# A change to a kernel

A Trainium2 kernel in raw Bass. Each change is traced through the code before it is run; then its result is given, and at the end why.

## The inputs

From the reference program:

~~~python
D_MODEL = 1024
BATCH = 1
SEQ = 512
DEPTH = 2
HEAD_DIM = 64
N_Q_HEADS = 8
N_KV_HEADS = 2
GQA_GROUP = N_Q_HEADS // N_KV_HEADS
WINDOW = 128
ROPE_THETA = 10000.0
RET_HEADS = 4
RET_QK_DIM = 128
RET_V_DIM = 2 * RET_QK_DIM
RET_CHUNK = 128
RET_THETA = 10000.0
D_FF = 4 * D_MODEL
EPS = 1e-6
ATT_Q = N_Q_HEADS * HEAD_DIM
ATT_KV = N_KV_HEADS * HEAD_DIM
RET_QK = RET_HEADS * RET_QK_DIM
RET_V = RET_HEADS * RET_V_DIM
SPLIT_SIZES = (ATT_Q, ATT_KV, ATT_KV, RET_QK, RET_QK, RET_V, RET_V, D_MODEL, D_MODEL)
W_IN = sum(SPLIT_SIZES)
SPLIT_POINTS = tuple(int(v) for v in np.cumsum(SPLIT_SIZES)[:-1])
CHUNK = 64
Q_BLOCK = 128
ATT_HEADS = 8
ATT_HEAD_DIM = 64
IDX_HEADS = 8
IDX_DIM = 64
TOPK_MAX = 256
ROPE_THETA_2 = 500000.0
ROPE_FRACTION_DIV = 4
GLA_HEADS = 4
GLA_DK = 128
GLA_DV = 256
GLA_GATE_RANK = 16
GLA_TAU = 16.0
D_FF_2 = 2816
CONV_WIDTH = 3
LN_EPS = 1e-5
DN_ALPHA = (2.0 * DEPTH) ** 0.25
DN_BETA = (8.0 * DEPTH) ** -0.25
IDXQ_WIDTH = IDX_HEADS * IDX_DIM
def setup_inputs(seed=0):
    out = dict(first_inputs(seed))
    for name, value in second_inputs(seed + 1).items():
        if name != "x":
            out[name + "_2"] = value
    return out
def setup_inputs(seed=0):
    import zlib
    import numpy as np
    out = dict(_drawn_inputs(seed))
    spreads = {}
    factors = {'sinks': 6.766,
     'gla_b_gate_2': 4.4,
     'gla_norm_g_2': 8.0,
     'b_mix_out_2': 2.699,
     'conv_b_2': 6.002}
    for name, (base, spread) in spreads.items():
        noise = np.random.default_rng([zlib.crc32(name.encode()), seed]).standard_normal(out[name].shape)
        drawn = base * np.exp(spread * noise) if base else spread * noise
        out[name] = __import__('jax').numpy.asarray(drawn.astype(out[name].dtype))
    for name, factor in factors.items():
        out[name] = (out[name] * factor).astype(out[name].dtype)
    return out
~~~

## The kernel

This version passes the check below. Parts that the changes do not touch are left out, as marked.

~~~python
from contextlib import ExitStack
import numpy as np
import concourse.bass as bass
from concourse import mybir
F32 = mybir.dt.float32
F32R = mybir.dt.float32r
I32 = mybir.dt.int32
ALU = mybir.AluOpType
ACT = mybir.ActivationFunctionType
AX = mybir.AxisListType.X
P = 128
D = 1024
S = 512
DEPTH = 2
KD = D // P
# ... lines 16 to 30 left out
DN_ALPHA = (2.0 * DEPTH) ** 0.25
ROPE_ORDER = np.r_[0:16, 32:48, 16:32, 48:64]
NPA = 33 + 4 * FF1_GROUPS
# ... lines 34 to 39 stand in the diff
def _cols(w, n=256):
    return [_panel(w[:, c:c + n]) for c in range(0, w.shape[1], n)]
def _stream(i):
    out = []
    for l in range(DEPTH):
        w = i["w_in"][l]
        q, k, v, rq, rk, rv, rg, ga, gb = np.split(w, [512, 640, 768, 1280, 1792, 2816, 3840, 4864], axis=1)
# ... lines 47 to 50 left out
        out += [qp[0], _panel(np.concatenate([k, v], 1)), qp[1]] + _cols(rq) + _cols(rk) + _cols(ga)
# ... lines 52 to 61 left out
    for l in range(DEPTH):
# ... lines 63 to 108 left out
CW = 1796
# ... lines 110 to 147 left out
class Steps:
    def __init__(self, eng, name, sem, marks, sems):
        self.eng, self.name, self.sem, self.marks, self.sems = eng, name, sem, marks, sems
        self.n = 0
    def after(self, *names, own=True):
        need = {}
        for name in names:
            if name is None or (name not in self.marks and not self.marks.get("complete")):
                continue
            who, n = self.marks[name]
            need[who] = max(need.get(who, 0), n)
        if own:
            need[self.name] = self.n
        for who, n in need.items():
            if n > 0:
                self.eng.wait_ge(self.sems[who], n)
    def done(self, instruction, *name):
        instruction.then_inc(self.sem, 1)
        self.n += 1
        if name:
            self.marks[name if len(name) > 1 else name[0]] = (self.name, self.n)
def program(nc, stream, x_in, consts_in, rot_in, vec_in, wgate_in, pos_in, out, marks):
    ctx = ExitStack()
    with ctx:
        def sb(name, shape, dt=F32):
            return ctx.enter_context(nc.sbuf_tensor(name, shape, dt))
        def sem(name):
            return ctx.enter_context(nc.semaphore(name))
        X = sb("x", [P, KD, S])
        XH, XL = sb("x_hi", [P, KD, S], F32R), sb("x_lo", [P, KD, S], F32R)
# ... lines 178 to 182 left out
        with nc.sbuf_tensor("arena", [P, 28, S], F32) as arena:
# ... lines 184 to 188 left out
        TMP = sb("tmp", [P, 4, S])
        CT = sb("ct", [P, CW])
        ROT = sb("rotary", [P, 2, S])
        VEC = sb("vec", [P, 2, VW])
        ST = sb("stats", [P, 108])
        WG = sb("w_gate", [P, S])
        PS = ctx.enter_context(nc.psum_tensor("ps", [P, 8, S], F32))
        raw_full = [sem("raw_full0"), sem("raw_full1")]
        hi_ready, lo_ready = sem("hi_ready"), sem("lo_ready")
        const_loaded, stored = sem("const_loaded"), sem("stored")
# ... lines 199 to 205 stand in the diff
        sems["up_read"] = up_read
        conv_begun, tap_added, gelu_done = sem("conv_begun"), sem("tap_added"), sem("gelu_done")
# ... lines 208 to 213 left out
        def const_dma(eng, dst, src, name):
            if n_consts[0]:
                eng.wait_ge(const_loaded, 16 * n_consts[0])
            eng.dma_start(dst, src).then_inc(const_loaded, 16)
            n_consts[0] += 1
            marks[name] = ("const", 16 * n_consts[0])
        def at_a(l):
            n = NPA * l
            return dict(q=n, kv=n + 1, rq=n + 3, rk=n + 5, ga=n + 7, rv0=n + 11, wa=n + 12, rv=n + 13, gb=n + 21, wb=n + 25,
                        wo=n + 29, ff=n + 33)
        def at_b(l):
            n = DEPTH * NPA + NPB * l
            return dict(iq=n, misc=n + 2, q=n + 3, k=n + 5, v=n + 7, ga=n + 9, gq=n + 13, gk=n + 15, wa=n + 17,
                        gv=n + 19, gb=n + 27, wb=n + 31, wo=n + 35, ff=n + 39)
        own_place = {at(l)["ff"] + p: p for at in (at_a, at_b) for l in range(DEPTH) for p in range(2)}
        own_place.update({at_b(l)["ff"] + 3 * FF2_GROUPS - 2 + p: p for l in range(DEPTH) for p in range(2)})
        own_place.update({at_b(l)["iq" if l == 0 else "misc"] + p: p for l in range(DEPTH) for p in range(2)})
# ... lines 231 to 237 left out
        def _(sp):
            sp.dma_start(RAW[:, 0, :], stream[0:1, :, :].rearrange("o p n -> p (o n)")).then_inc(raw_full[0], 16)
            for c in range(4):
# ... lines 241 to 247 stand in the diff
                    sp.wait_ge(lo_ready, 2 * i + s + 1)
                    sp.dma_start(RAW[:, s, :], stream[bass.ds(2 * i + s, 1), :, :].rearrange("o p n -> p (o n)"))\
                        .then_inc(raw_full[s], 16)
            for k in range(KD):
                sp.wait_ge(sems["act"], marks.get(("b", DEPTH - 1, "ln2_x", k), ("act", 1))[1])
                sp.dma_start(out.rearrange("(k p) s -> p k s", p=P)[:, k, :], X[:, k, :]).then_inc(stored, 16)
            sp.wait_ge(stored, 16 * KD)
        @block.gpsimd
        def _(pool):
# ... lines 257 to 273 left out
            for end in sorted(c for c, p in own_place.items() if p == 0) + [NPANELS]:
                if end > first:
                    with pool.Fori(0, (end - first) // 2) as i:
                        low_half(first, i, 0)
                        low_half(first, i, 1)
# ... lines 279 to 284 stand in the diff
            g1, g2 = FF1_GROUPS * DEPTH, FF2_GROUPS * l
            return 4 * (g1 + g2), 8 * (g1 + g2), 4 * g1 + 2 * g2
# ... lines 287 to 297 left out
        def pairs_a(l):
            out = []
            for i in range(16):
                n, j = i // 4, i % 4
                k0, nk = max(n - 1, 0), min(n + 1, 2)
# ... lines 303 to 309 stand in the diff
            out = []
            for i in range(16):
                b, j = i // 4, i % 4
                out.append(dict(nk=(b + 1) * P, part=b, q=AR[:, j, b * P:(b + 1) * P], k=AR[:, 4 + j, 0:(b + 1) * P],
                                v=lambda kb, j=j: AR[:, 14 + kb, 2 * j * 64:(2 * j + 2) * 64],
                                mask=mask_b(b), sink=None,
                                ready=[("b", l, "roped", 7)] + [("read", "b", l, "av", p, m) for p in range(2) for m in range(2)],
# ... lines 317 to 330 left out
        def steps_of(pairs, t):
            ends = [sum(step_sizes(t)[:i + 1]) for i in range(len(step_sizes(t)))]
            return [pairs[end - n:end] for end, n in zip(ends, step_sizes(t))]
# ... lines 334 to 341 left out
        def tiles_in(t, i):
            return sum(pieces(t)[:i + 2]) // 2 - sum(pieces(t)[:i + 1]) // 2
        def run(work, n=1):
            for _ in range(n):
                next(work, None)
# ... lines 347 to 371 left out
        def _(pe):
            T = Steps(pe, "pe", sems["pe"], marks, sems)
# ... lines 374 to 389 left out
            def gemm_tiles(n, kt, ms, xh, xl, ready, name, halves=False, columns=slice(0, S)):
                pe.wait_ge(lo_ready, n + 3)
                for m in range(ms):
                    b = next_bank(name(m))
                    T.after(bank_reader[b], own=False)
                    for k in range(kt):
                        if m == 0:
                            T.after(ready(k), own=False)
                        if halves and k == kt // 2:
                            yield
                        c = (k * ms + m) * P
                        mm = split_products(PS[:, b, columns], k, k == kt - 1, high(n)[:, c:c + P], low(n)[:, c:c + P],
                                            xh[:, k, columns], xl[:, k, columns])
                    T.done(mm, *name(m))
                    bank_reader[b] = ("read",) + name(m)
                    if m == ms - 1:
                        marks[("panel", n)] = marks[name(m)]
                    yield
# ... lines 408 to 459 left out
            def tok_tiles(n, ready, name, halves=False):
                s = n % 2
                pe.wait_ge(lo_ready, n + 3)
                for t in range(NB):
# ... lines 464 to 466 left out
                    for k in range(KD):
# ... lines 468 to 470 left out
                        xh, xl = XH[:, k, t * P:(t + 1) * P], XL[:, k, t * P:(t + 1) * P]
# ... lines 472 to 482 left out
            def tok_pair(n, name, ready, t, l):
                for p in range(2):
                    yield from tok_tiles(n + p, ready, lambda m: (t, l, name, p, m))
            def column_sums(src, kt, bank, ready, after, name):
                T.after(*after, own=False)
                for k in range(kt):
                    T.after(ready(k), own=False)
                    mm = pe.matmul(PS[:, bank, :], CT[:, 128:256], src(k), start=(k == 0), stop=(k == kt - 1))
                    T.done(mm, *name, k)
                marks[name] = marks[name + (kt - 1,)]
            def token_sums(acc, bank, ready, name):
                T.after(ready, bank_reader[bank], own=False)
# ... lines 495 to 500 stand in the diff
                    pe.matmul(PS[:, bank, 0:2 * P], CT[:, 128:256], CT[:, 0:256], start=True, stop=True)
            def token_columns(src, bank, n, first=True, last=True):
                for c in range(NB):
                    mm = pe.matmul(PS[:, bank, n * c:n * (c + 1)], src[:, c * P:(c + 1) * P], CT[:, 128:128 + n],
                                   start=first and c == 0, stop=last, skip_group_check=True)
                return mm
            def offset_sum(t, l, which, bank, ready):
                T.after(ready, bank_reader[bank], own=False)
                mm = pe.matmul(PS[:, bank, :], CT[:, 128:256], X[:, 0, :], start=True, stop=True)
                T.done(mm, t, l, which + "_c")
                bank_reader[bank] = (t, l, which + "_shifted", KD - 1)
            def layer_sums(t, l, which, bank):
# ... lines 513 to 523 left out
                spread(bank + 2, (t, l, which + "_minus_mean"), (t, l, which + "_mean"), 0)
                bank_reader[bank + 1] = (t, l, which + "_token_ms")
                bank_reader[bank + 2] = (t, l, which + "_centered", KD - 1)
# ... lines 527 to 529 left out
            def spread(bank, ready, name, column=104):
                T.after(ready, bank_reader[bank], own=False)
                for c in range(column, column + NB):
                    o = (c - column) * P
                    mm = pe.matmul(PS[:, bank, o:o + P], ST[:, c:c + 1].broadcast_to([P, P]), CT[:, 0:128],
                                   start=True, stop=True)
                T.done(mm, *name)
            def inverse_deviation(bank, t, l, which):
# ... lines 538 to 541 left out
                bank_reader[bank] = (t, l, which + "_root")
                keep_clock(bank + 1, 1)
# ... lines 544 to 551 stand in the diff
                    nk = steps[i][0]["nk"]
                    for u, U in enumerate(steps[i]):
                        for v in range(2):
                            h = slice(64 * v, 64 * v + 64)
                            if u == 0:
                                T.after(*U["ready"], (t, l, "s_read", i - 1) if i else bank_reader[4 + v], own=False)
                            mm = pe.matmul(PS[:, 4 + v, u * nk:(u + 1) * nk], U["q"][h], U["k"][h], start=True, stop=True)
                    T.done(mm, t, l, "s", i)
                def transposes(i):
                    w = len(steps[i]) * steps[i][0]["nk"]
                    T.after((t, l, "p", i), *[(t, l, "pt_read", i - 1)] if i else bank_reader[6:8], own=False)
                    for v in range(2):
                        for c in range(0, w, P):
                            mm = pe.transpose(PS[:, 6 + v, c:c + P], probs(i, w)[:, v, c:c + P], CT[:, 0:128])
                    T.done(mm, t, l, "pt", i)
                def outputs(i):
                    n = steps[i][0]["nk"] // P
                    T.after((t, l, "pt_read", i), (t, l, "o_read", i - 1) if i else bank_reader[2], own=False)
                    for u, U in enumerate(steps[i]):
# ... lines 571 to 623 left out
            def ffn(l, t, ff, groups, kt, base_t, base_d, base_h, h_ready, behind_panel=None, behind_tile=None):
# ... lines 625 to 754 left out
                else:
                    for b in range(4, 8):
                        bank_reader[b] = (t, l, "ffn_out")
                    for k in range(KD):
                        marks[(t, l, "ffn_out", k)] = ("down_added", done - 2 * (KD - 1 - k))
# ... lines 760 to 765 stand in the diff
                u_ready = lambda k: (t, l, "u_lo", k)
# ... lines 767 to 775 stand in the diff
                for _ in keys:
                    pass
                gemm_first(w["q"] + 2, KD, 2, XH, XL, u_ready, lambda m: (t, l, "q", 2 + m), lambda k: (t, l, "u_read", k))
                marks[(t, l, "u_read", KD - 1)] = marks[(t, l, "q", 3)]
                T.after(("read", t, l, "q", 5), bank_reader[6], own=False)
                for n in range(NB):
                    mm = pe.transpose(PS[:, 6, n * P:(n + 1) * P], AR[:, 18, n * P:(n + 1) * P], CT[:, 0:128])
                T.done(mm, t, l, "v_tok")
                def retention_tiles(p, halves=False):
                    return gemm_tiles(w["rq"] + p, KD, 2, XH, XL, h_ready, lambda m: (t, l, "rqk", 2 * p + m), halves)
                gemm_first(w["rq"], KD, 2, XH, XL, h_ready, lambda m: (t, l, "rqk", m), high_ready=lambda k: (t, l, "h_hi", k))
                bank_reader[6] = (t, l, "v_read")
                T.after("consts_a", own=False)
                def fillers():
                    for p in range(1, 4):
                        yield from retention_tiles(p, True)
# ... lines 792 to 798 stand in the diff
                    else:
                        gemm_first(w["wa"], 4, 4, YH, YL, lambda k: (t, l, "ao_lo", k), lambda m: (t, l, "wa", m),
# ... lines 801 to 803 left out
                def fillers():
                    for h in range(RET_HEADS):
                        yield from gemm_tiles(w["rv"] + 2 * h + 1, KD, 2, XH, XL, h_ready, lambda m: (t, l, "rg", h, m))
                        if h + 1 < RET_HEADS:
                            yield from tok_tiles(w["rv"] + 2 * h + 2, h_ready, lambda m: (t, l, "rv", h + 1, m))
                    yield from gates
# ... lines 810 to 812 left out
                fill = fillers()
                for h in range(RET_HEADS):
                    q, k, v = AR[:, 6 + h, :], AR[:, 10 + h, :], values_a(h).rearrange("p a (b e) -> p (a b) e", b=2)
                    run(fill)
# ... lines 817 to 821 left out
                    for c in range(NB):
                        mm = pe.transpose(PS[:, 5, c * P:(c + 1) * P], k[:, c * P:(c + 1) * P], CT[:, 0:128])
# ... lines 824 to 859 left out
            for l in range(DEPTH):
# ... lines 861 to 895 left out
                def fillers():
                    for p in range(3, 4):
                        yield from gemm_tiles(w["ga"] + p, KD, 2, XH, XL, h_ready, lambda m: (t, l, "ga", 2 * p + m), True)
                    for p in range(2):
                        yield from gemm_tiles(w["gq"] + p, KD, 2, XH, XL, h_ready, lambda m: (t, l, "gq", 2 * p + m), True)
                    for p in range(2):
                        yield from tok_tiles(w["gk"] + p, h_ready, lambda m: (t, l, "gk", p, m), True)
# ... lines 903 to 938 left out
                def fillers():
                    for h in range(GLA_HEADS):
                        if h + 1 < GLA_HEADS:
                            yield from tok_tiles(w["gv"] + 2 * h + 1, h_ready, lambda m: (t, l, "gv", h + 1, m))
                        yield from gemm_tiles(w["gv"] + min(2 * h + 2, 7), KD, 2, XH, XL, h_ready, lambda m: (t, l, "gr", h, m))
                    yield from gates
# ... lines 945 to 948 left out
                for h in range(GLA_HEADS):
# ... lines 950 to 954 left out
                    def kv(c):
# ... lines 956 to 994 left out
        def _(act):
            A = Steps(act, "act", sems["act"], marks, sems)
            def hi(c, k=0, i=0, used=None):
                if not k and c >= NPANELS:
                    return
                s = c % 2
                act.wait_ge(raw_full[s], 16 * (c // 2 + 1) + 8 * k * i)
                if used is not None:
                    act.wait_ge(*used)
                elif c >= 2 and c not in own_place:
                    act.wait_ge(*panel_used(c - 2))
                wh = WH[:, s, :] if k else high(c)
                for o in range(0, columns_used(c), 2 * S):
                    act.activation(wh[:, o:o + 2 * S], RAW[:, s, o:o + 2 * S], ACT.Copy)\
                       .then_inc(hi_ready, PANEL // columns_used(c))
            def panel_used(c):
                who, n = marks.get(("panel", c), ("pe", 1))
                return sems[who], n
# ... lines 1013 to 1016 left out
            def read(name, dst, func=ACT.Copy, *after, **kw):
                A.after(name, *after)
                A.done(act.activation(dst, bank_of(*name), func, **kw), *(("read",) + name))
            def split_hi(dst, src, after, name, own=True):
                A.after(*after, own=own)
                A.done(act.activation(dst, src, ACT.Copy), *name)
            def squares(src, kt, dst, ready, used, name):
                for k in range(kt):
                    A.after(ready(k), used(k))
                    A.done(act.activation(dst(k), src(k), ACT.Square), *name, k)
                    yield
            def norm_squares(t, l, which, x_ready):
                return squares(lambda k: X[:, k, :], KD, lambda k: TMP[:, k % 2, :], x_ready,
                               lambda k: (t, l, which + "_acc", max(k - 2, 1)) if k >= 2 else None, (t, l, which + "_sq"))
            def root(sums, n, eps, name, after):
# ... lines 1032 to 1038 stand in the diff
                    n, nk, c = len(steps[i]), steps[i][0]["nk"], 32 + 16 * (i % 2)
                    pr = probs(i, n * nk)
# ... lines 1041 to 1053 left out
                def read_transposes(i):
                    w = len(steps[i]) * steps[i][0]["nk"]
                    A.after((t, l, "pt", i), (t, l, "o", i - 2) if i >= 2 else None)
                    A.done(act.activation(probs_t(i, w), PS[:, 6:8, 0:w], ACT.Copy), t, l, "pt_read", i)
                def read_outputs(i):
                    n = len(steps[i])
                    A.after((t, l, "o", i))
                    A.done(act.activation(steps[i][0]["o"](n), PS[:, 2, 0:n * P].rearrange("p (u s) -> p u s", u=n), ACT.Copy),
# ... lines 1062 to 1068 stand in the diff
                        read_transposes(i)
                    if i:
# ... lines 1071 to 1073 left out
                    if i <= last:
                        run(fillers, tiles_in(t, i))
# ... lines 1076 to 1080 left out
                for _ in fillers:
# ... lines 1082 to 1092 left out
            def mixer_gemms(l, w, t, gates, squared=iter(())):
# ... lines 1094 to 1129 left out
            def ffn(l, t, ff, groups, kt, base_t, base_d, base_h, beside=iter(())):
# ... lines 1131 to 1156 left out
                def up(gc, gi, i):
# ... lines 1158 to 1160 left out
                    final = kt == 2 and gi == 0 and gc == groups - 1
                    for p in range(2):
# ... lines 1163 to 1195 left out
                        if kt == 4:
                            for m in range(2):
# ... lines 1198 to 1201 left out
                                act.activation(YH[:, 4 * buf + j, :], AR[:, 4 + j, :], ACT.Copy).then_inc(hid_hi, 1)
                    if kt == 2:
# ... lines 1204 to 1206 left out
                        for m in range(2):
                            if not (gi == 0 and gc < 2):
                                act.wait_ge(down_full, CREDIT + base_d + 8 * (g - 1))
                            act.activation(YH[:, 2 * buf + m, :], AR[:, 6 + m, :], ACT.Copy).then_inc(hid_hi, 1)
# ... lines 1211 to 1246 left out
            def token_root(bank, ready, name):
                A.after(ready)
                sums = PS[:, bank, 0:S:P] if name[0] == "f" else PS[:, bank, 0:NB]
                A.done(act.activation(ST[:, 100:104], sums, ACT.Sqrt, scale=1.0 / D, bias=ST[:, 96:97]), *name)
            def norm(t, l, which, squared, bank, second_panel, to_x=False):
                for _ in squared:
# ... lines 1253 to 1256 left out
                for k in range(KD):
                    if to_x and k == 4:
                        hi(second_panel + 1, used=panel_used(second_panel - 3))
                    src = X[:, k, :] if to_x else TMP[:, k % 2, :]
                    hn = ("b", 0, "x_hi", k) if to_x else (t, l, ("h_hi" if which == "n1" else "h2_hi"), k)
                    split_hi(XH[:, k, :], src, [(t, l, which + "_scaled", k)], hn, own=False)
            def entry(l):
                t = "a"
                x_ready = lambda k: ("x_in", k // 2) if l == 0 else (t, l - 1, "ffn_out", k)
                squared = norm_squares(t, l, "n1", x_ready)
                def stream_hi(k):
                    A.after(x_ready(k), "vec%d" % l)
# ... lines 1269 to 1284 stand in the diff
            marks["vec0"] = ("first_vec", 16)
            const_dma(act, CT[:, 0:256], consts_in[0, :, 0:256], "ident_ones")
# ... lines 1287 to 1289 left out
            entries = [entry(l) for l in range(DEPTH)]
            for l in range(DEPTH):
                w, t = at_a(l), "a"
# ... lines 1293 to 1299 stand in the diff
                    read((t, l, "q", m), AR[:, m, :])
                token_root(4, (t, l, "n1_ms"), (t, l, "n1_root"))
                hi(w["kv"] + 1)
# ... lines 1303 to 1309 stand in the diff
                    read((t, l, "q", m), AR[:, m, :])
                for n in range(NB):
                    A.after((t, l, "v_tok"), (t, l, "n1_inverse"))
# ... lines 1313 to 1319 stand in the diff
                def filler_reads():
                    for p in range(1, 4):
                        yield from retention_reads(p)
                    for p in range(4):
                        hi(w["ga"] + p + 1)
                        for m in range(2):
                            read((t, l, "ga", 2 * p + m), G[:, 2 * p + m, :], ACT.Sigmoid)
                            if (p, m) == (3, 1):
                                hi(w["wa"])
                            yield
                    for m in range(2):
                        read((t, l, "rv", 0, m), values_a(0)[:, m, :])
                        yield
                for _ in retention_reads(0):
                    pass
                if l == 0:
# ... lines 1336 to 1342 stand in the diff
                    const_dma(act, ROT[:, :, :], rot_in[0], ("rot", l + 1, 0))
                def rv_reads(h):
                    hi(w["rv"] + 2 * h + 1)
                    for m in range(2):
                        read((t, l, "rv", h, m), values_a(h)[:, m, :], ACT.Copy, (t, l, "ao_lo", 3),
# ... lines 1348 to 1362 left out
                for h in range(RET_HEADS + 1):
                    run(reads)
                    if h < RET_HEADS:
                        A.after((t, l, "rkt", h), (t, l, "kv", h - 1) if h else (t, l, "pt"))
# ... lines 1367 to 1385 left out
                squared = norm_squares(t, l, "n2", lambda k: ("read", t, l, "wo", k))
# ... lines 1387 to 1409 left out
            for l in range(DEPTH):
# ... lines 1411 to 1452 left out
                def filler_reads():
                    for p in range(3, 4):
                        yield from gate_a_reads(p)
                    for p in range(2):
                        hi(w["gq"] + p + 1)
                        for m in range(2):
                            read((t, l, "gq", 2 * p + m), YSCR[:, KD + 4 + 2 * p + m, :])
                            if (p, m) == (1, 1):
                                hi(w["gk"] + 1)
                            yield
                    for p in range(2):
                        for m in range(2):
                            tok_read("gk", p, m)
                            if (p, m) == (0, 1):
                                hi(w["wa"])
                            yield
# ... lines 1469 to 1492 left out
                def gv_reads(h):
                    hi(w["gv"] + max(2 * h, 1))
                    for m in range(2):
                        A.after((t, l, "gv_mean", h, m), (t, l, "g_out", h - 2, 7) if h >= 2 else None)
                        for c in range(2):
                            e, mean = slice(256 * c, 256 * c + 256), 4 * (h % 2) + 2 * m + c
# ... lines 1499 to 1502 left out
                def filler_reads():
                    for h in range(GLA_HEADS):
                        if h + 1 < GLA_HEADS:
                            yield from gv_reads(h + 1)
                        hi(w["gv"] + min(2 * h + 3, 8))
                        for m in range(2):
                            read((t, l, "gr", h, m), AR[:, 8 + 2 * (h % 2) + m, :], ACT.Silu,
                                 (t, l, "r_gated", h - 2, m) if h >= 2 else (t, l, "totals", 1))
                            yield
                    yield from gates
# ... lines 1513 to 1527 left out
                for h in range(GLA_HEADS + 1):
# ... lines 1529 to 1536 left out
                    run(reads)
                    if h < GLA_HEADS:
                        for e in range(2):
                            A.after((t, l, "g_out", h, 7), (t, l, "r_lo", 2 * h - 1) if h else None)
                            A.done(act.activation(AR[:, 18 + e, :], PS[:, 6 + e, :], ACT.Copy, scale=GLA_DK ** -0.5),
                                   t, l, "o_copied", h, e)
                        marks[(t, l, "o_out_read", h)] = ("act", A.n)
                        if h + 1 < GLA_HEADS:
                            run(reads)
                def layer_squares(which):
                    return squares(lambda k: X[:, k, :], KD, lambda k: square_of(which, k),
# ... lines 1548 to 1551 left out
                for which, gain in (("ln1", VB["ln1_g"]), ("ln2", VB["ln2_g"])):
                    if which == "ln2":
                        if l + 1 < DEPTH:
                            hi(at_b(l + 1)["iq"] + 1)
                        warm_root()
                        squaring = layer_squares("ln2")
                    for _ in squaring:
                        pass
# ... lines 1560 to 1565 stand in the diff
                            b = VEC[:, l % 2, gain + k + 8:gain + k + 9]
                            A.after((t, l, which + "_scaled", k), own=False)
                            A.done(act.activation(XH[:, k, :], X[:, k, :], ACT.Identity, bias=b), t, l, which + "_hi", k)
                            if which == "ln2":
                                marks[(t, l + 1, "x_hi", k)] = ("act", A.n)
                        j = k - 2
                        if j >= 0:
                            b = VEC[:, l % 2, gain + j + 8:gain + j + 9]
                            A.after((t, l, which + "_scaled", j), (t, l, which + "_split", j) if split else None, own=False)
                            if which == "ln1":
                                A.after((t, l, "ln1_b"), own=False)
                                A.done(act.activation(X[:, j, :], X[:, j, :], ACT.Identity, scale=DN_ALPHA,
                                                      bias=ST[:, 8 + j:9 + j]), t, l, "x2_scaled", j)
                            else:
                                A.done(act.activation(X[:, j, :], X[:, j, :], ACT.Identity, bias=b), t, l, "ln2_x", j)
                        if which == "ln2" and l + 1 < DEPTH and k in (3, KD + 1):
# ... lines 1582 to 1589 left out
        def _(dve):
            V = Steps(dve, "dve", sems["dve"], marks, sems)
# ... lines 1592 to 1597 stand in the diff
            def rope(x, swap, name, after, part=TMP[:, 2, :], columns=slice(0, S)):
                V.after(*after)
# ... lines 1600 to 1605 left out
                V.done(dve.tensor_tensor(x, x, part, ALU.add), *name)
# ... lines 1607 to 1609 left out
            def sums(src, ready, name):
                for k in range(1, KD - 1 if name[0] == "f" else KD):
                    a = src(0) if k == 1 else TMP[:, 2, :]
                    V.after(ready(0) if k == 1 else None, ready(k))
                    V.done(dve.tensor_tensor(TMP[:, 2, :], a, src(k), ALU.add), *name, k)
# ... lines 1615 to 1617 left out
            def shift(t, l, which, k):
                V.after((t, l, which + "_c"), (t, l, "x_scaled" if which == "ln1" else "x2_scaled", k), own=False)
                V.done(dve.scalar_tensor_tensor(X[:, k, :], PS[:, 4, :], -1.0 / P, X[:, k, :], ALU.mult, ALU.add),
# ... lines 1621 to 1675 left out
            def attention(pairs, l, t, beside):
# ... lines 1677 to 1792 left out
            def ffn(l, t, groups, kt, base_t, base_d, base_h, adding):
# ... lines 1794 to 1848 left out
                def down(gc, gi, i):
                    g = gc + gi * i
                    for m in range(8):
                        dve.wait_ge(down_full, CREDIT + base_d + 8 * g + m + 1)
                        dve.wait_ge(down_added, CREDIT + base_d + 8 * g + m - 7)
                        dve.tensor_tensor(X[:, m, :], X[:, m, :], PS[:, 4 + m % 4, :], ALU.add).then_inc(down_added, 1)
# ... lines 1855 to 1859 left out
                def down_pair(g):
                    for m in range(8):
                        dve.wait_ge(down_full, CREDIT + base_d + 8 * g + 2 * m + 2)
                        dve.wait_ge(down_added, CREDIT + base_d + 8 * g + m - 7)
                        dve.tensor_tensor(X[:, m, :], X[:, m, :], PS[:, 4 + m % 4, :], ALU.add).then_inc(down_added, 2)
                        dve.wait_ge(down_added, CREDIT + base_d + 8 * g + 2 * m + 2)
                        layer_tile(t, l, "ln2", m)
# ... lines 1867 to 1881 left out
                for _ in adding:
                    pass
            entries = [entry(l) for l in range(DEPTH)]
            for l in range(DEPTH):
                t = "a"
                for b in range(4):
                    marks[(t, l, "mask", b)] = marks.get("consts_a", ("const", 16))
                for _ in entries[l]:
# ... lines 1890 to 1893 left out
                token_inverse(t, l, "n1")
# ... lines 1895 to 1904 stand in the diff
                        rope(AR[:, 6 + j, :], SWAP_R, (t, l, "roped", 5 + j), [("read", t, l, "rqk", j), ("rot", l, 1)],
                             YSCR[:, KD + 7, :])
                        yield
                attention(pairs_a(l), l, t, retention_ropes())
                branch_gate(l, t)
                def per_chunk(c0):
                    return CT[:, c0:c0 + P].unsqueeze(1).broadcast_to([P, NB, P])
                def chunks(ap):
                    return ap.rearrange("p (c i) -> p c i", c=NB)
                for h in range(RET_HEADS + 1):
                    if h:
                        V.after((t, l, "r_sq", h - 1, 0), (t, l, "r_sq", h - 1, 1))
                        V.done(dve.tensor_tensor(AR[:, 2, :], AR[:, 2, :], AR[:, 3, :], ALU.add), t, l, "r_sq_sum", h - 1)
# ... lines 1918 to 1951 left out
            for l in range(DEPTH):
# ... lines 1953 to 2028 left out
                def value_mean(h, m):
                    mean = ST[:, 4 * (h % 2) + 2 * m:4 * (h % 2) + 2 * m + 2]
# ... lines 2031 to 2046 left out
                for h in range(GLA_HEADS + 1):
# ... lines 2048 to 2052 left out
                    if h:
                        V.after((t, l, "o_sq", h - 1, 0), (t, l, "o_sq", h - 1, 1))
                        V.done(dve.tensor_tensor(TMP[:, 0, :], TMP[:, 0, :], TMP[:, 1, :], ALU.add), t, l, "o_sq_sum", h - 1)
# ... lines 2056 to 2074 left out
                mixer_gemms(l, t)
                for which in ("ln1", "ln2"):
# ... lines 2077 to 2085 stand in the diff
                        b = VB["ln1_b"]
                        V.after()
# ... lines 2088 to 2093 left out
                    V.done(dve.tensor_tensor(sums_of_squares, PS[:, bank + 3, 0:S:P], ST[:, 4:8], ALU.add), t, l, which + "_token_ms")
                    token_inverse(t, l, which)
                    centre_all(0)
# ... lines 2097 to 2103 stand in the diff
                            V.done(dve.scalar_tensor_tensor(X[:, k, :], X[:, k, :], VEC[:, l % 2, g:g + 1],
                                                            PS[:, bank + 3, :], ALU.mult, ALU.mult), t, l, which + "_scaled", k)
                        j = k - 1
                        if k and (which == "ln1" or l + 1 < DEPTH):
                            b = (VB["ln1_b"] if which == "ln1" else VB["ln2_b"]) + j
                            V.after((t, l, which + "_hi", j), own=False)
                            V.done(dve.scalar_tensor_tensor(XL[:, j, :], X[:, j, :], VEC[:, l % 2, b:b + 1],
                                                            XH[:, j, :].bitcast(F32), ALU.add, ALU.subtract),
                                   t, l, which + "_split", j)
                            marks[(t, l, "ln1_lo", j) if which == "ln1" else (t, l + 1, "x_lo", j)] = ("dve", V.n)
def kernel(**inputs):
# ... lines 2115 to 2118 left out
    wgate = np.zeros((DEPTH, NB, 32, S), np.float32)
    for l in range(DEPTH):
        wgate[l, :, 0:GLA_RANK] = i["gla_w_gate_2"][l]
        wgate[l, :, GLA_RANK] = i["gla_b_gate_2"][l]
    arrays = {
        "stream": _stream(i), "x_t": np.ascontiguousarray(i["x"][0].T), "consts": consts, "rot": rot,
        "vectors": _vectors(i), "w_gate_in": wgate.reshape(DEPTH, P, S),
# ... lines 2126 to 2133 left out
    marks = {}
# ... lines 2135 to 2139 left out
~~~

## The check

Each version is built for the chip and then run in the instruction-level simulator with its race detector on. The run must end, and the outputs must be finite and agree with the reference within bounds. A version can fail by a data race, a semaphore race, a deadlock, NaN or inf, wrong values, a read of memory that it has not written, or a refusal by the build. The simulator fills memory that was never written with NaN and refuses most reads of bytes that still belong to an earlier tile. The race detector takes semaphore waits and drains, with what follows from them, as order. Queue order serves between TensorE's matmuls and transposes, except in the row-tile case below; on another engine it does not order a compute instruction's write after an earlier compute instruction's read, whatever the distance. It also counts as data races, when nothing orders them, two engines on one PSUM bank and 32-partition quadrant, reads included; two matmuls from different row tiles of one tiling mode into one bank and quadrant; and two Pool instructions in which different Q7 cores both read or both write the same 16 partitions, the cores being counted from each operand's start partition. A wait on an engine's compute instruction covers its earlier compute instructions. Most reads of SBUF or PSUM bytes last written under another tensor's name are refused, padding included.

## Change 1, to the kernel above

~~~diff
--- before.py
+++ after.py
@@ -34,6 +34,7 @@
 NPB = 39 + 3 * FF2_GROUPS
 NPANELS = DEPTH * (NPA + NPB)
 CREDIT = 8
+POOL_CENTRED = (3, 4, 5, 6, 7)
 def _panel(rows):
     kt = rows.shape[0] // P
     return rows.reshape(kt, P, rows.shape[1]).transpose(1, 0, 2).reshape(P, -1)
@@ -199,7 +200,7 @@
         x_loaded = [sem("x_loaded%d" % c) for c in range(4)]
         first_low, first_vec = sem("first_low"), sem("first_vec")
         up_full, down_full, down_added = sem("up_full"), sem("down_full"), sem("down_added")
-        sems = dict(pe=sem("pe_done"), act=sem("act_done"), dve=sem("dve_done"), const=const_loaded,
+        sems = dict(pool=sem("pool_centred"), pe=sem("pe_done"), act=sem("act_done"), dve=sem("dve_done"), const=const_loaded,
                     up_full=up_full, down_full=down_full, down_added=down_added, x0=x_loaded[0], x1=x_loaded[1], x2=x_loaded[2],
                     x3=x_loaded[3], first_vec=first_vec, up_read=None)
         up_read, hid_ready, hid_hi, hid_lo = sem("up_read"), sem("hid_ready"), sem("hid_hi"), sem("hid_lo")
@@ -241,7 +242,6 @@
                 k = slice(2 * c, 2 * c + 2)
                 sp.dma_start(X[:, k, :], x_in.rearrange("(k p) s -> p k s", p=P)[:, k, :]).then_inc(x_loaded[c], 16)
                 marks[("x_in", c)] = ("x%d" % c, 16)
-            sp.wait_ge(x_loaded[2], 16)
             sp.dma_start(RAW[:, 1, :], stream[1:2, :, :].rearrange("o p n -> p (o n)")).then_inc(raw_full[1], 16)
             with sp.Fori(1, NPANELS // 2) as i:
                 for s in range(2):
@@ -279,6 +279,11 @@
                 for c in range(end - (end - first) % 2, min(end + 2, NPANELS)):
                     low_half(c, 0, 0)
                 first = end + 2
+            t, l = "b", DEPTH - 1
+            pool.wait_ge(sems["act"], marks.get((t, l, "mean_kept"), ("act", 1))[1])
+            for n, k in enumerate(POOL_CENTRED):
+                pool.tensor_tensor(X[:, k, :], X[:, k, :], TMP[:, 3, :], ALU.add).then_inc(sems["pool"], 1)
+                marks[(t, l, "ln2_centered", k)] = ("pool", n + 1)
         def bases(t, l):
             if t == "a":
                 return 4 * FF1_GROUPS * l, 8 * FF1_GROUPS * l, 4 * FF1_GROUPS * l
@@ -303,7 +308,7 @@
                 out.append(dict(nk=nk * P, part=n, q=AR[:, j, n * P:(n + 1) * P], k=AR[:, 4, k0 * P:(k0 + nk) * P],
                                 v=lambda kb, k0=k0: AR[:, 5, (k0 + kb) * P:(k0 + kb + 1) * P],
                                 mask=CT[:, 1796 - nk * P:1796], sink=2 * j,
-                                ready=[("a", l, "v_read"), ("a", l, "roped", 4)],
+                                ready=[("a", l, "v_read"), ("a", l, "roped", 4), ("a", l, "roped", j | 1)],
                                 o=lambda m, n=n, j=j: AR[:, 14 + j:14 + j + m, n * P:(n + 1) * P]))
             return out
         def pairs_b(l):
@@ -495,6 +500,10 @@
                 for c in range(NB):
                     mm = pe.matmul(PS[:, bank, c:c + 1], acc[:, c * P:(c + 1) * P], CT[:, 128:129], start=True, stop=True)
                 T.done(mm, *name)
+            def start_clock(n):
+                T.after("warm_tile", own=False)
+                for _ in range(n):
+                    pe.matmul(PS[:, 7, 0:2 * P], TMP[:, 3, 0:P], TMP[:, 3, 0:2 * P], start=True, stop=True)
             def keep_clock(bank, n):
                 T.after(bank_reader[bank], own=False)
                 for _ in range(2 * n):
@@ -544,8 +553,9 @@
                 spread(bank + 1, (t, l, which + "_inverse"), (t, l, which + "_spread"))
                 bank_reader[bank + 1] = (t, l, which + "_scaled", KD - 1)
                 keep_clock(bank, 2)
-            def attention(pairs, l, t, fillers):
+            def attention(pairs, l, t, fillers, ahead=0):
                 ring[0] = 2
+                run(fillers, ahead)
                 steps = steps_of(pairs, t)
                 last = len(steps) - 1
                 def scores(i):
@@ -760,6 +770,7 @@
                     marks[("panel", end - 1)] = ("up_full", base_t + 4 * groups)
                     marks[("panel", end - 2)] = ("up_full", base_t + 4 * groups - 2)
                 marks[(t, l, "ffn_out")] = ("down_added", done)
+            start_clock(5)
             for l in range(DEPTH):
                 w, t = at_a(l), "a"
                 h_ready = lambda k: (t, l, "h_lo", k)
@@ -767,9 +778,11 @@
                 gemm_first(w["q"], KD, 2, XH, XL, u_ready, lambda m: (t, l, "q", m), high_ready=lambda k: (t, l, "u_hi", k))
                 if l == 0:
                     T.after("ident_ones", own=False)
+                keys = gemm_tiles(w["kv"], KD, 2, XH, XL, u_ready, lambda m: (t, l, "q", 4 + m), True)
+                if l == 0:
+                    run(keys, 2)
                 token_sums(TMP[:, 2, :], 4, (t, l, "n1_acc", KD - 1), (t, l, "n1_ms"))
                 bank_reader[4] = (t, l, "n1_root")
-                keys = gemm_tiles(w["kv"], KD, 2, XH, XL, u_ready, lambda m: (t, l, "q", 4 + m))
                 run(keys)
                 spread(5, (t, l, "n1_inverse"), (t, l, "n1_spread"))
                 bank_reader[5] = (t, l, "n1_scaled", KD - 1)
@@ -792,7 +805,7 @@
                     for p in range(4):
                         yield from gemm_tiles(w["ga"] + p, KD, 2, XH, XL, h_ready, lambda m: (t, l, "ga", 2 * p + m), True)
                     yield from tok_tiles(w["rv0"], h_ready, lambda m: (t, l, "rv", 0, m), True)
-                attention(pairs_a(l), l, t, fillers())
+                attention(pairs_a(l), l, t, fillers(), 2 if l == 0 else 0)
                 for p in range(2):
                     if p:
                         gemm(w["wa"] + p, 4, 4, YH, YL, lambda k: (t, l, "ao_lo", k), lambda m: (t, l, "wa", 4 * p + m))
@@ -1032,7 +1045,7 @@
                 A.after(*after)
                 e = 96 if eps == EPS else 97
                 A.done(act.activation(TMP[:, 3, :], sums, ACT.Sqrt, scale=1.0 / n, bias=ST[:, e:e + 1]), *name)
-            def attention(pairs, l, t, fillers):
+            def attention(pairs, l, t, fillers, ahead=0):
                 steps = steps_of(pairs, t)
                 last = len(steps) - 1
                 def exponentials(i):
@@ -1062,7 +1075,7 @@
                            t, l, "o_read", i)
                 exponentials(0)
                 exponentials(1)
-                run(fillers, tiles_in(t, -1))
+                run(fillers, tiles_in(t, -1) + ahead)
                 done = 0
                 for i in range(last + 2):
                     if i <= last:
@@ -1269,16 +1282,17 @@
                     g = VA["g_mix"] + k
                     A.done(act.activation(XH[:, k, :], X[:, k, :], ACT.Copy, scale=VEC[:, l % 2, g:g + 1]), t, l, "u_hi", k)
                 for k in range(KD):
-                    if l == 0 and k == 4:
-                        run(squared, 2)
+                    if l == 0 and k == 6:
+                        hi(at_a(l)["kv"])
                         yield
                     stream_hi(k)
                     yield
                     if l and k < 6:
                         run(squared)
                         yield
-                hi(at_a(l)["kv"])
-                yield
+                if l:
+                    hi(at_a(l)["kv"])
+                    yield
                 for _ in squared:
                     pass
             act.dma_start(VEC[:, 0, :], vec_in[0]).then_inc(first_vec, 16)
@@ -1293,7 +1307,6 @@
                 for _ in entries[l]:
                     pass
                 if l == 0:
-                    const_dma(act, CT[:, 256:CW], consts_in[0, :, 256:CW], "consts_a")
                     const_dma(act, ROT[:, :, :], rot_in[0], ("rot", l, 0))
                 warm_root()
                 for m in range(2):
@@ -1303,7 +1316,11 @@
                 read((t, l, "q", 4), AR[:, 4, :])
                 read((t, l, "q", 5), AR[:, 18, :])
                 hi(w["q"] + 3)
+                if l == 0:
+                    const_dma(act, CT[:, 256:CW], consts_in[0, :, 256:CW], "consts_a")
                 for k in range(KD):
+                    if k == 6:
+                        hi(w["rq"] + 1)
                     split_hi(XH[:, k, :], TMP[:, k % 2, :], [(t, l, "n1_scaled", k), (t, l, "u_read", k)], (t, l, "h_hi", k),
                              own=False)
                 for m in range(2, 4):
@@ -1313,7 +1330,8 @@
                     c = slice(n * P, (n + 1) * P)
                     A.done(act.activation(AR[:, 5, c], PS[:, 6, c], ACT.Copy, scale=ST[:, 104 + n:105 + n]), t, l, "v_read")
                 def retention_reads(p):
-                    hi(w["rq"] + p + 1)
+                    if p:
+                        hi(w["rq"] + p + 1)
                     for m in range(2):
                         read((t, l, "rqk", 2 * p + m), AR[:, 6 + 2 * p + m, :])
                         yield
@@ -1336,7 +1354,7 @@
                     const_dma(act, VEC[:, 1, :], vec_in[1], "vec1")
                 A.after((t, l, "roped", 3))
                 const_dma(act, ROT[:, :, :], rot_in[1], ("rot", l, 1))
-                attention(pairs_a(l), l, t, filler_reads())
+                attention(pairs_a(l), l, t, filler_reads(), 1 if l == 0 else 0)
                 hi(w["wa"] + 1)
                 if l + 1 < DEPTH:
                     A.after((t, l, "roped", 12))
@@ -1560,6 +1578,9 @@
                     A.after((t, l, which + "_token_ms"), "eps")
                     A.done(act.activation(ST[:, 100:104], ST[:, 100:104], ACT.Sqrt, scale=1.0 / D, bias=ST[:, 97:98]),
                            t, l, which + "_root")
+                    if which == "ln2" and l == DEPTH - 1:
+                        A.after((t, l, "ln2_mean"))
+                        A.done(act.activation(TMP[:, 3, :], PS[:, 2, :], ACT.Copy), t, l, "mean_kept")
                     split = which == "ln1" or l + 1 < DEPTH
                     for k in range(KD + 2):
                         if k < KD and split:
@@ -1592,6 +1613,7 @@
             dve.sem_inc(down_added, CREDIT)
             V.done(dve.memset(ST[:, 96:97], EPS))
             V.done(dve.memset(ST[:, 97:98], LN_EPS), "eps")
+            V.done(dve.memset(TMP[:, 3, 0:2 * P], 1.0), "warm_tile")
             def lo(dst, src, high, after, name, own=True):
                 V.after(*after, own=own)
                 V.done(dve.tensor_tensor(dst, src, high.bitcast(F32), ALU.subtract), *name)
@@ -1895,10 +1917,11 @@
                 for e in range(2):
                     V.after((t, l, "n1_spread"), ("rot", l, 0))
                     V.done(dve.tensor_tensor(ROT[:, e, :], ROT[:, e, :], PS[:, 5, :], ALU.mult))
-                for j in (0, 1, 4):
+                early = (0,) if l == 0 else (0, 1, 4)
+                for j in early:
                     rope(AR[:, j, :], SWAP_A, (t, l, "roped", j), [("read", t, l, "q", j)])
                 scale_again(t, l, VA["g_mix"])
-                for j in (2, 3):
+                for j in [j for j in (4, 1, 2, 3) if j not in early]:
                     rope(AR[:, j, :], SWAP_A, (t, l, "roped", j), [("read", t, l, "q", j)])
                 def retention_ropes():
                     for j in range(8):
@@ -2077,9 +2100,11 @@
                     if which == "ln2":
                         ffn(l, t, FF2_GROUPS, 2, *bases(t, l), iter(()))
                     bank = 4 if which == "ln1" else 0
+                    final = which == "ln2" and l == DEPTH - 1
                     def centre_all(k):
-                        V.after((t, l, which + "_mean"), own=False)
-                        V.done(dve.tensor_tensor(X[:, k, :], X[:, k, :], PS[:, bank + 2, :], ALU.add), t, l, which + "_centered", k)
+                        V.after((t, l, "mean_kept") if final else (t, l, which + "_mean"), own=False)
+                        mean = TMP[:, 3, :] if final else PS[:, bank + 2, :]
+                        V.done(dve.tensor_tensor(X[:, k, :], X[:, k, :], mean, ALU.add), t, l, which + "_centered", k)
                     minus_mean, sums_of_squares = ST[:, 0:NB], ST[:, 100:104]
                     totals = PS[:, bank + 1, 0:NB * OWN_COLUMNS:OWN_COLUMNS]
                     if which == "ln1":
@@ -2097,7 +2122,7 @@
                     centre_all(1)
                     for k in range(KD + 1):
                         if k < KD:
-                            if k > 1:
+                            if k > 1 and not (final and k in POOL_CENTRED):
                                 centre_all(k)
                             V.after((t, l, which + "_centered", k), (t, l, which + "_spread"), own=False)
                             g = (VB["ln1_g"] if which == "ln1" else VB["ln2_g"]) + k
~~~

### Trace

1. Hunks in order.
 - `POOL_CENTRED` names X tiles 3 to 7; `sems` gains `pool`.
 - SP loses `sp.wait_ge(x_loaded[2], 16)` before the panel 1 DMA.
 - Pool adds five `tensor_tensor` on X and TMP[:,3].
 - `pairs_a` readiness gains `roped j | 1`.
 - PE gets `start_clock(5)` on TMP[:,3,0:256] and bank 7, an `ahead` count in `attention`, and `keys` with half tiles.
 - ACT `attention` gets `ahead`; `entry` moves `hi(kv)` to k == 6 and drops `run(squared, 2)`.
 - `consts_a` moves after the ROT load; `hi(rq+1)` moves into the `h_hi` loop.
 - ACT copies bank 2 into TMP[:,3] as `mean_kept`.
 - DVE adds the `warm_tile` memset, reorders ropes for l = 0, and leaves centring 3..7 of the last ln2 to Pool.

2. SP: the removed wait stood before a write of RAW[:,1]. That is the first use of the slot, and `raw_full[1]` still gets 16. X readers keep their own `x0`..`x3` waits. No data path used the removed wait.

3. `start_clock`: who writes TMP[:,3,0:256] first? `V.done(dve.memset(TMP[:, 3, 0:2 * P], 1.0), "warm_tile")`, and PE does `T.after("warm_tile")`. The operands are fp32 SBUF, 128 stationary columns and 256 moving, and 1 KiB of bank 7: legal. The matmuls carry no increment; a later ACT or DVE write of TMP[:,3] follows a wait on some later PE instruction, which covers them. The next bank 7 user is PE or waits on PE.

4. Entry on ACT, l = 0. Could postponed squares lock against DVE? `stream_hi(k)` waits for `x_in`, `vec0` and ACT's own earlier instructions; `hi(1)` waits only for raw_full[1] (c < 2, so no panel_used). ACT therefore reaches `for _ in squared` without needing DVE, and DVE sums then proceed whatever their place beside u_lo. Panel order stays 0, 1, 2, 3.

5. `keys`, l = 0: `run(keys, 2)` is one whole tile (half, end); `token_sums` writes bank 4; the next `run(keys)` does half of tile 1; `spread(5)` follows. For l = 1 the spread falls inside tile 0. Splitting an accumulation is harmless unless its bank is 4 or 5. `next_bank` is left out; `ring[0] = 2` in attention and the explicit use of banks 4 to 7 there suggest low banks. The panel is available, since `hi(kv)` ended in the entry.

6. `hi(rq+1)` at k == 6. With n the base, rq+1 = n+4, and panel_used is n+2 = w["q"]+2. The sequence kv n+1, kv+1 n+2, q+3 n+3, then n+4 is kept, and `retention_reads(0)` now skips it. Does PE's n+2 need h_hi 6? It reads u through `u_ready`, and ACT has already read q 4 and 5, so it finishes alone. raw_full for n+4 needs low of n+2, which needs only the earlier hi. No cycle.

7. Constants: `const_dma` waits for the previous count and increments by 16 in one chain; the marks follow the new order. PE's `T.after("consts_a")` and the DVE mask marks resolve to the new number. Printed readers before it use CT[:,0:256] or ROT.

8. Ropes, l = 0: DVE order is 0, scale_again, 4, 1, 2, 3. Step 0 of the scores begins at j = 0 and waits for roped 4 and roped 1, so tiles 0, 1 and 4 are done. Could step 0 also hold j = 2 or 3, as only u == 0 waits? `step_sizes` is left out; before the change, roped 4 preceded roped 2 and 3, so that same reading would already have been unordered in a version that passes the detector. Later steps wait for `s_read` of the step before, and a step starting at j = 2 now waits for roped 3. For l = 1 the order is 0, 1, 4 as before.

9. `ahead`: PE runs 2 halves, which is one tile (rqk 2), from panel rq+1, whose hi is now done before ACT's attention. ACT reads one more tile, `tiles_in(t, -1) + 1`, so the two streams match. ACT's first filler read runs `hi(rq+2)` only after `exponentials(0)` and `exponentials(1)`. If PE ran more than rqk 2 and 3 before scores(1), it would wait on panel rq+2 while ACT waits on scores(1). That depends on lines 571 to 623, left out; up to two halves in between stays inside panel rq+1. The printed lines do not form the cycle.

10. Last ln2, TMP[:,3]: ACT writes it after root, which waits for `token_ms`, and after `ln2_mean`. Earlier TMP users feeding those sums are thus finished. Bank 2 holds PE's spread mean; ACT alone reads it now, since DVE's `mean = TMP[:, 3, :] if final`. PE's `bank_reader[bank + 2]` is centred 7, a Pool mark (5), itself behind mean_kept, so reuse is ordered.

11. Pool centring: it waits for sems["act"] at mean_kept. Is X[:,3..7] free? The DVE down sums precede token_ms on DVE, ACT's squares precede mean_kept on ACT with its own wait, and PE's X reads precede the mean. Both operands are SBUF fp32, legal for Pool; the Trainium skill's GPSIMD page says Pool cannot access PSUM, and the ACT copy to TMP avoids that. Start partitions are equal, so each core touches its own 16.

12. Readers: DVE's scale of tile k waits on `ln2_centered, k` = ("pool", k-2), values 1 to 5, and sems["pool"] exists. DVE skips centre_all for these, so nothing overwrites the marks or adds twice; 0, 1 and 2 are centred on DVE after mean_kept. The mean's sign is unchanged (ADD of minus mean).

13. Cycle check at the end: token_ms, root, mean_kept, then Pool and DVE; root needs no centring. token_inverse waits for root only. It closes.

14. Forecast: no fault follows from the printed lines. The riskiest new access is Pool's write of X, closed by `pool.wait_ge(sems["act"], ...mean_kept...)` and by DVE's wait on the Pool mark. What remains is the filler lead against scores(1), which rests on unseen counts and would show as a deadlock.

Verdict before the run: it passes the check (chance of passing: 79 in 100).

### Result

The version passed the check.

## Why change 1 passed

A near version failed with a data race:

~~~text
RaceCondition: Single-core race (core 0)
READ(arena) without proper synchronization with prior op WRITE(arena) which is DVE instruction #50, but this READ is only synchronized with DVE instructions through #46.
Prior Instruction I-20572 : DVE TensorTensor wait:S[dve_done]>=49 out=[dt.float32@arena_set+512:[[14336, 128], [1, 512]]] in=[dt.float32@arena_set+512:[[14336, 128], [1, 512]], dt.float32@tmp_set+1024:[[2048, 128], [1, 512]]] op=AluOpType.add  update:S[dve_done]++1
[cut]
~~~

From that version to this one:

~~~diff
--- before.py
+++ after.py
@@ -309,5 +309,5 @@
                                 v=lambda kb, k0=k0: AR[:, 5, (k0 + kb) * P:(k0 + kb + 1) * P],
                                 mask=CT[:, 1796 - nk * P:1796], sink=2 * j,
-                                ready=[("a", l, "v_read"), ("a", l, "roped", 4)],
+                                ready=[("a", l, "v_read"), ("a", l, "roped", 4), ("a", l, "roped", j | 1)],
                                 o=lambda m, n=n, j=j: AR[:, 14 + j:14 + j + m, n * P:(n + 1) * P]))
             return out
~~~

The place most easily broken is the rope order in layer 0. `early = (0,) if l == 0 else (0, 1, 4)` and the loop over `(4, 1, 2, 3)` make DVE rope tile 0, then 4, then 1, 2, 3. A wait on `roped 4` used to cover tile 1 as well; now tile 1 comes later.

The added `("a", l, "roped", j | 1)` restores the order. For j = 0 it names `roped 1`, and DVE's queue puts 0 and 4 before that. `scores` waits only at `u == 0`, so the first pair's list must serve any neighbour in its step too, such as j = 1 (`step_sizes` is left out).

The near version lacks only this entry. Its message names DVE #50, a `TensorTensor` add writing arena offset 512, which is `AR[:, 1, :]`: the last add of `rope`. The reader was synchronized only through #46, likely `roped 4`. The message cuts the reader off; likely it is PE's first score step.

Tiles 2 and 3 have a second guard. ACT runs `A.after((t, l, "roped", 3))` before `attention`, and DVE's own `attention` comes after those ropes in its queue. The line that marks `s_read` is left out, but on either engine `s_read` of step 0, awaited by step 1, follows those ropes. Before the change `roped 4` came after `roped 1`.

The deciding rule is the check's: a read on one engine of what another engine writes needs an order that semaphore waits give. The architecture page also calls unsynced access a real hazard.

The trace in hindsight. Step 8 decided it: it found the order 0, 4, 1, 2, 3 and closed it with the wait on `roped 1`, the very line the near version lacks. For tiles 2 and 3 it leaned on the earlier version passing, because `step_sizes` is left out; the printed `A.after((t, l, "roped", 3))` covers every step after step 0 if ACT makes `s_read`, and DVE's queue order covers them if DVE does. Step 3's claims about later users of bank 7 and TMP[:,3], step 5's bank choice and step 9's filler lead rested on left-out lines. The pass settles them for this check: no race and no deadlock was found. A run on a chip was not run.

To carry over. When a change reorders producers on one engine, recheck every consumer whose single wait covered several of them by queue order, above all where one wait serves a whole group of reads.
